# A change to a kernel

A Trainium2 kernel in raw Bass. Each change is traced through the code before it is run; then its result is given, and at the end why.

## The inputs

From the reference program:

~~~python
D_MODEL = 1024
BATCH = 1
SEQ = 512
DEPTH = 1
DEC_BATCH = 8
DEC_SEQ = 8
PAST_LEN = 2048
PAGE_SIZE = 128
A_GROUPS = ((128, 1), (512, 4), (2048, 16))
A_N_GROUPS = 3
A_HEADS = 8
A_HEAD_DIM = 64
A_WIDTH = A_HEADS * A_HEAD_DIM
A_STEPS = 128
A_BLOCK = 128
B_CHUNK = 128
B_GROUPS = 8
B_WIDTH = D_MODEL
B_GROUP_DIM = B_WIDTH // B_GROUPS
MOE_GROUPS = 4
MOE_EXPERTS_PER_GROUP = 4
MOE_EXPERTS = MOE_GROUPS * MOE_EXPERTS_PER_GROUP
MOE_TOP_K = 2
MOE_HIDDEN = 512
EPS = 1e-6
IN_COLS = 3 * A_N_GROUPS * A_WIDTH + 2 * B_WIDTH + 2 * D_MODEL
kernel_name = 'hybrid_dilated_attn_sgu_hmoe_step'
_drawn_inputs = setup_inputs
def setup_inputs(seed: int = 0) -> dict:
    key = jax.random.key(seed)
    ks = iter(jax.random.split(key, 40))
    def nrm(shape, scale):
        return jax.random.normal(next(ks), shape, jnp.float32) * scale
    L, D = DEPTH, D_MODEL
    x_prompt = nrm((BATCH, SEQ, D), 1.0)
    x_sample = nrm((DEC_BATCH, DEC_SEQ, D), 1.0)
    cache_kv_w128 = nrm((L, DEC_BATCH, min(A_GROUPS[0][0], PAST_LEN), 2, A_HEADS, A_HEAD_DIM), 1.0)
    cache_kv_w512 = nrm((L, DEC_BATCH, min(A_GROUPS[1][0], PAST_LEN), 2, A_HEADS, A_HEAD_DIM), 1.0)
    cache_kv_w2048 = nrm((L, DEC_BATCH, min(A_GROUPS[2][0], PAST_LEN), 2, A_HEADS, A_HEAD_DIM), 1.0)
    c_prompt = nrm((BATCH, D), 1.0)
    c_sample = nrm((DEC_BATCH, D), 1.0)
    return {
        'x_prompt': x_prompt,
        'x_sample': x_sample,
        'cache_kv_w128': cache_kv_w128,
        'cache_kv_w512': cache_kv_w512,
        'cache_kv_w2048': cache_kv_w2048,
        'c_prompt': c_prompt,
        'c_sample': c_sample,
        'w_ada': nrm((L, D, 6 * D), 0.5 * D ** -0.5),
        'b_ada': nrm((L, 6 * D), 0.02),
        'norm1_g': 1.0 + nrm((L, D), 0.05),
        'norm2_g': 1.0 + nrm((L, D), 0.05),
        'w_in': nrm((L, D, IN_COLS), D ** -0.5),
        'sgu_ln_g': 1.0 + nrm((L, B_WIDTH), 0.05),
        'sgu_ln_b': nrm((L, B_WIDTH), 0.02),
        'sgu_w': jnp.tril(nrm((L, B_GROUPS, B_CHUNK, B_CHUNK), B_CHUNK ** -0.5)),
        'sgu_b': 1.0 + nrm((L, B_GROUPS, B_CHUNK), 0.1),
        'w_pa': nrm((L, A_WIDTH, D), A_WIDTH ** -0.5),
        'w_pb': nrm((L, B_WIDTH, D), B_WIDTH ** -0.5),
        'w_o': nrm((L, D, D), D ** -0.5),
        'w_route_group': nrm((L, D, MOE_GROUPS), D ** -0.5),
        'b_route_group': nrm((L, MOE_GROUPS), 0.01),
        'w_route_expert': nrm((L, MOE_GROUPS, D, MOE_EXPERTS_PER_GROUP), D ** -0.5),
        'b_route_expert': nrm((L, MOE_GROUPS, MOE_EXPERTS_PER_GROUP), 0.01),
        'w_gate': nrm((L, MOE_EXPERTS, D, MOE_HIDDEN), D ** -0.5),
        'w_up': nrm((L, MOE_EXPERTS, D, MOE_HIDDEN), D ** -0.5),
        'w_down': nrm((L, MOE_EXPERTS, MOE_HIDDEN, D), MOE_HIDDEN ** -0.5),
        'normf_g': 1.0 + nrm((D,), 0.05),
        'w_ada_final': nrm((D, 2 * D), 0.5 * D ** -0.5),
        'b_ada_final': nrm((2 * D,), 0.02),
    }
def setup_inputs(seed=0):
    import zlib
    import numpy as np
    out = dict(_drawn_inputs(seed))
    spreads = {}
    factors = {'cache_kv_w128': 5.943,
     'cache_kv_w512': 2.905,
     'norm2_g': 3.394,
     'sgu_ln_b': 2.753,
     'sgu_b': 4.274,
     'b_route_group': 8.0,
     'b_route_expert': 8.0,
     'cache_kv_w2048': 4.329}
    for name, (base, spread) in spreads.items():
        noise = np.random.default_rng([zlib.crc32(name.encode()), seed]).standard_normal(out[name].shape)
        drawn = base * np.exp(spread * noise) if base else spread * noise
        out[name] = __import__('jax').numpy.asarray(drawn.astype(out[name].dtype))
    for name, factor in factors.items():
        out[name] = (out[name] * factor).astype(out[name].dtype)
    return out
~~~

## The kernel

This version passes the check below. Parts that the changes do not touch are left out, as marked.

~~~python
from contextlib import ExitStack
import numpy as np
import concourse.bass as bass
from concourse import mybir
F32 = mybir.dt.float32
F32R = mybir.dt.float32r
U32 = mybir.dt.uint32
ALU = mybir.AluOpType
ACT = mybir.ActivationFunctionType
AX = mybir.AxisListType
P = 128
D = 1024
KD = D // P
SEQ, NB, NT = 512, 8, 8
NS = NB * NT
TILES = 5
ROWS = [P] * 4 + [NS]
TOK = SEQ + NS
H, DH = 8, 64
AW = H * DH
# ... lines 21 to 23 left out
CH = 512
# ... lines 25 to 55 left out
def constants():
# ... lines 57 to 65 left out
    row = sample_row(r // H, r % H)
    put("dmask", P, np.zeros((P, AW)))
    put("seltok", P, np.zeros((P, NT)))
    c[row, CST["dmask"][0]:CST["dmask"][1]] = (r % H)[:, None] == np.arange(AW)[None, :] // DH
    c[row, CST["seltok"][0]:CST["seltok"][1]] = (r // H)[:, None] == np.arange(NT)[None, :]
# ... lines 71 to 87 left out
def prompt_bias():
    s = slopes()
    q, k = np.arange(P)[:, None], np.arange(P)[None, :]
    out = np.full((4, P, H, P), NEG, np.float32)
    for kind, g, dist, ok in ((0, 0, q + P - k, k >= q), (1, 0, q - k, k <= q), (2, 1, 4 * (q - k), k <= q),
                              (3, 2, 4 * (q - k), (k <= q) & ((q - k) % 4 == 0))):
        dist = dist.astype(np.float32)
        for hp in range(H):
# ... lines 96 to 99 left out
def sample_bias():
    s = slopes()
    out = np.zeros((P, 3, KEYS), np.float32)
    for g, dil in enumerate(DILS):
        for t in range(NT):
            for h in range(H):
# ... lines 106 to 133 left out
class Ring:
# ... lines 135 to 137 left out
        self.users, self.first = [], {}
        self.turn, self.at, self.before = list(range(len(banks))), [], []
    def stage(self, name, uses, user):
        self.first[name] = len(self.users)
        self.users += [user] * uses
        for _ in range(uses):
            b = self.turn.pop(0)
            self.turn.append(b)
            earlier = [m for m, used in enumerate(self.at) if used == b]
            self.before.append(earlier[-1] if earlier else None)
            self.at.append(b)
    def rotate(self, turn):
        self.turn = list(turn)
    def bank(self, m):
        return self.banks[self.at[m]]
    def wait_empty(self, pe, m):
        if self.before[m] is not None:
            self.wait_emptied(pe, self.before[m])
    def wait_emptied(self, eng, m):
        user = self.users[m]
        eng.wait_ge(self.emptied[user], self.users[:m + 1].count(user))
    def wait_filled(self, eng, m):
        eng.wait_ge(self.filled, m + 1)
    def done(self, m):
        return self.emptied[self.users[m]]
def build(nc, t, out):
    ctx = ExitStack()
    with ctx:
# ... lines 166 to 176 left out
        arena = ctx.enter_context(nc.sbuf_tensor("arena", [P, STAT0 + 672], F32))
# ... lines 178 to 207 left out
        h4_raw = at(HT0, KD, TOK)[:, :, SEQ:TOK]
        h4, h4_lo = parts(KEPT0, KEPT0 + KD * NS, KD, NS)
        mix = at(MIX0, TILES, D)
# ... lines 211 to 221 left out
        xc = at(WK0 + 7168, KD, SEQ)
        obP = [parts(WK0 + half * HALF, KEPT0 + half * HALF, 4, SEQ) for half in range(2)]
        ob4_raw = at(WK0 + SLOT, KD, NS)
        sguw = sgub = at(WK0 + 12288, H, P)
        sguT = at(WK0 + 13312, H, P)
        sgu_sum = at(WK0 + 5120, 2, CH)
        sguTs = at(WK0 + 14336, H, NS)
# ... lines 229 to 237 left out
        scs = [at(MIX0, H, 2 * P), at(MIX0 + 11264, H, 2 * P)]
        pT = at(MIX0 + 13312, 2, H, P)
        abias = at(MIX0 + 15360, 2, H, P)
# ... lines 241 to 301 left out
        ahead = [at(WK0 + 12288, 4, CH), at(TAIL0 + 2 * D, 4, CH)]
# ... lines 303 to 311 left out
        sgubT, sgubTs = stat[:, 640:648], stat[:, 648:656]
# ... lines 313 to 320 left out
        mm_filled, mm_act, mm_dve = sem("mm_filled"), sem("mm_act"), sem("mm_dve")
        tp_filled, tp_act, tp_dve = sem("tp_filled"), sem("tp_act"), sem("tp_dve")
        act_step, dve_step, pool_step = sem("act_step"), sem("dve_step"), sem("pool_step")
# ... lines 324 to 339 left out
        sgu_in, ln_in, lnvar, lnsqrt, vn_done, vout = (sem(n) for n in (
            "sgu_in", "ln_in", "lnvar", "lnsqrt", "vn_done", "vout"))
# ... lines 342 to 346 left out
            return [sem(f"{name}{n}") for n in range(2)]
        half_in = [sem(f"half_in{n}") for n in range(MOE_SLOTS)]
        ahead_in = pair("ahead_in")
        idx_in, xg_in, dest_in, y_out = pair("idx_in"), pair("xg_in"), pair("dest_in"), pair("y_out")
        x_filled, x_hi, x_lo, gate_read, gate_filled, sg_done, up_read, up_filled, ac_done = (sem(n) for n in (
            "x_filled", "x_hi", "x_lo", "gate_read", "gate_filled", "sg_done", "up_read", "up_filled", "ac_done"))
        at_filled, at_hi, at_lo, y0_filled, y1_filled, y0_out, y1_out, e_hi, e_lo = (sem(n) for n in (
            "at_filled", "at_hi", "at_lo", "y0_filled", "y1_filled", "y0_out", "y1_out", "e_hi", "e_lo"))
        sq3, var3, sqrt3, y_done, y_final = (sem(n) for n in ("sq3", "var3", "sqrt3", "y_done", "y_final"))
        yg_in = [sem(f"yg_in{i}") for i in range(TILES)]
        x2_done, y_zero, y_zeroed, spread_done, y_gathered, y_gated = (sem(n) for n in (
            "x2_done", "y_zero", "y_zeroed", "spread_done", "y_gathered", "y_gated"))
        pool_turn = sem("pool_turn")
        x1_in, x1_done, h2_done, rt_in, rt_exp_in, rt_exp, mask_done, rows_done, zero_out, tok_out = (
            sem(n) for n in ("x1_in", "x1_done", "h2_done", "rt_in", "rt_exp_in", "rt_exp", "mask_done", "rows_done",
                             "zero_out", "tok_out"))
        vn_scaled = sem("vn_scaled")
        mix_hi, mix_lo = sem("mix_hi"), sem("mix_lo")
        sgub_in, ob_hi, ob_lo = sem("sgub_in"), sem("ob_hi"), sem("ob_lo")
        sq2, var2, sqrt2 = sem("sq2"), sem("var2"), sem("sqrt2")
        h2_out, wrt_zero, shift_in = sem("h2_out"), sem("wrt_zero"), sem("shift_in")
        z_done, sqa = pair("z_done"), sem("sqa")
        lgT_filled, lgT_out, before_done = sem("lgT_filled"), sem("lgT_out"), sem("before_done")
        hot_done, hot_filled, slot_ready = sem("hot_done"), sem("hot_filled"), sem("slot_ready")
        kv_out, abias_in, scored, exped, oin_in, lse_dif, lse_exp, oc_done = (
            sem(n) for n in ("kv_out", "abias_in", "scored", "exped",
                             "oin_in", "lse_dif", "lse_exp", "oc_done"))
        mm = Ring([psum[:, b, :] for b in range(5)], mm_filled, mm_act, mm_dve)
        ada_bank = psum[:, 5, :]
        tp = Ring([psum[:, b, :] for b in (6, 7, 5)], tp_filled, tp_act, tp_dve)
        tp.rotate((0, 1))
        tp.stage("c", 2, "dve")
        tp.stage("h", 2 * TILES, "act")
        tp.stage("mod", 1, "dve")
        mm.stage("v", 2 * TILES, "act")
# ... lines 382 to 389 stand in the diff
        GT = [(g, i, [i - 1, i] if g == 0 and i else [i]) for g in range(3) for i in range(4)]
        for g in range(3):
            if g == 0:
                mm.stage("q0", TILES, "act")
            mm.stage(f"k{g}", TILES, "dve")
            mm.stage(f"w{g}", TILES, "act")
            tp.stage(f"qk{g}", 1 + TILES, "act")
            for i in range(6):
                if i < 4:
                    mm.stage(f"s{g}{i}", 2 * len(GT[4 * g + i][2]), "dve")
                if i == 5 and g < 2:
                    mm.stage(f"q{g + 1}", TILES, "act")
                if i >= 2:
                    tp.stage(f"p{g}{i - 2}", 2 * len(GT[4 * g + i - 2][2]), "act")
                    mm.stage(f"o{g}{i - 2}", 1, "dve")
        PT_AT = 11
        KT_USER = ["act", "dve"] * 6 + ["act"]
        tp.rotate((0, 1, 2))
        for b in range(NB + 2):
            if b < NB:
                for x in range(XT):
                    if b and x == PT_AT:
                        tp.stage(f"pt{b - 1}", 1, "dve")
                    tp.stage(f"kt{b}x{x}", 1, KT_USER[x])
                mm.stage(f"ss{b}", 1, "dve")
            if b >= 2:
                tp.stage(f"ot{b - 2}", 1, "act")
            if b == NB:
                mm.stage("ga0", TILES, "act")
                tp.stage(f"pt{b - 1}", 1, "dve")
            if 1 <= b <= NB:
                mm.stage(f"so{b - 1}", 1, "dve")
            if 1 <= b <= 4:
                tp.stage(f"o{b - 1}", 1, "act")
        mm.stage("ga1", TILES, "act")
        mm.stage("pa", 2 * TILES, "dve")
        tp.rotate((0, 1))
        THIRD_LAST = max(m for m, used in enumerate(tp.at) if used == 2)
        tp.stage("shift", 3, "dve")
        tp.stage("mix", 2, "dve")
        mm.stage("wo", 2 * TILES, "dve")
        Z_ORDER = [z for i in range(TILES + 2) for z in ([(i, 0)] if i < TILES else []) + ([(i - 2, 1)] if i >= 2 else [])]
        tp.stage("z", 2 * TILES, "act")
        mm.stage("lgT", TILES - 1, "act")
        mm.stage("rt", 1, "dve")
        tp.stage("pos", 1, "dve")
# ... lines 436 to 456 left out
        def put_chunks(name, last, w, js, between=None):
            for j, pair_ in zip(js, last):
                for m, h in zip(pair_, halves(w, j)):
                    put(name, [m], h)
                    split[-1] = True
                    if between is not None:
                        put_ada(between, 1)
        def paired(name, j):
            return name != "wo" and (name, j) not in (("v", 0), ("gb", 0))
        def columns_first(name):
            return name[0] in "qu" or name in ("gb", "pb", "ga0", "ga1")
        def tile_order(name, j):
            return (4, 0, 1, 2, 3) if paired(name, j) else (0, 1, 2, 3, 4)
        def bank_of(name, j, i):
            return mm.first[name] + TILES * j + tile_order(name, j).index(i)
        def projected(name, n=1):
            return [(bank_of(name, j, 0), mm.first[name] + TILES * j + TILES - 1) for j in range(n)]
# ... lines 474 to 484 left out
        put_chunks("gb", projected("gb", 2), w_in, [QKV // CH + 6 + j for j in range(2)])
        put_chunks("pb", projected("pb", 2), t["w_pb"][0], range(2))
        for g in range(3):
            for j, x in enumerate("qkw"):
                put_chunks(f"{x}{g}", projected(f"{x}{g}"), w_in, [3 * j + g], between=g + 1)
# ... lines 490 to 531 left out
        def wait_slot_read(eng, n):
            last = slot_last[n]
            if isinstance(last, tuple):
                eng.wait_ge(ada_read if last[0] == "ada" else tp_filled, last[1] + 1)
            else:
                eng.wait_ge(mm_filled, last + 1)
        def wait_samples_read(eng, n):
            if n in lead_of:
# ... lines 540 to 542 left out
                else:
                    mm.wait_filled(eng, bank_of(name, j, 4))
        def wait_keys_read(eng, n):
            b, x = divmod(n, XT)
            quad = [x < x1_ for _, x1_ in QUADS].index(True)
            if quad == 3:
                eng.wait_ge(mm_filled, mm.first[f"ss{b}"] + 1)
            else:
                eng.wait_ge(kt_read, 3 * b + quad + 1)
        def store_rows(eng, G):
            eng.wait_ge(ada_out, G + 1)
            for j in range(4):
                r, at_ = 4 * (G - 1) + j, 32 * j
                cols = slice((r % 6) * CH, (r % 6 + 1) * CH)
                eng.dma_start(modp[r // 6:r // 6 + 1, cols], row_a[at_:at_ + 1, :]).then_inc(row_out, 16)
                eng.dma_start(mods[r // 6].rearrange("(b t) n -> b t n", t=NT)[:, :, cols],
                              row_a[at_ + 1:at_ + 9, :].unsqueeze(1).to_broadcast([NB, NT, CH])).then_inc(row_out, 16)
# ... lines 560 to 566 left out
        def _(sp):
# ... lines 568 to 581 left out
            def load(w, e, at_, h):
                src = w[bass.ds(e, 1)] if at_ < 4 else w[bass.ds(e, 1), :, h * CH:(h + 1) * CH]
                src = src.rearrange("a (k p) n -> p (a k) n", p=P)
                src = src[:, 4 * h:4 * h + 4, :] if at_ < 4 else src
                sp.dma_start(expert_half(at_ + h)[0], src).then_inc(half_in[at_ + h], 16)
            for at_ in range(3):
                last = max(n for n in range(N_SLOTS) if n % SLOTS == at_)
                wait_slot_read(sp, last)
                load(t[("w_gate", "w_up")[at_ // 2]][0], 0, at_ - at_ % 2, at_ % 2)
            sp.wait_ge(mm_filled, mm.first["wo"] + 2 * TILES)
            for h in range(2):
                load(t["w_down"][0], 0, 4, h)
            sp.wait_ge(mm_filled, mm.first["lgT"] + TILES - 1)
            load(t["w_up"][0], 0, 2, 1)
            def next_pair(w, at_, read, n, e):
                for h in range(2):
                    sp.wait_ge(read[h], n)
                    load(w, e, at_, h)
            gate1 = t["w_gate"][0][1].rearrange("(k p) n -> p k n", p=P)
            sp.dma_start(ahead[0], gate1[:, 0:4, :]).then_inc(ahead_in[0], 16)
            sp.wait_ge(h2_out, 16 * TILES)
            sp.dma_start(ahead[1], gate1[:, 4:8, :]).then_inc(ahead_in[1], 16)
# ... lines 604 to 624 left out
        def _(pool):
# ... lines 626 to 651 left out
            pool.dma_start(stat[0:H, 384:512], t["sgu_b"][0]).then_inc(sgu_in, 16)
# ... lines 653 to 663 left out
            tp.wait_filled(pool, tp.first["sgu"] + 1)
            pool.dma_start(sgub, t["sgu_b"].rearrange("a g t -> a (g t)").partition_broadcast(P)).then_inc(sgub_in, 16)
            for i in range(TILES):
                add_shift(i, mix[:, i, :], lnb, vn_scaled, vn_done)
            pool.wait_ge(vn_done, TILES)
            pool.dma_start(out["sgu_v"], mix[0:NS, 4, :]).then_inc(vout, 16)
            for i in range(TILES):
                mm.wait_emptied(pool, bank_of("pb", 1, i))
                if i < 4:
                    pool.dma_start(mixd[:, i::4, :], mixc[:, i::4, :]).then_inc(mix_out, 16)
                else:
                    pool.dma_start(mixd4, mix[0:NS, 4, :]).then_inc(mix_out, 16)
            for g in range(3):
                if g == 0:
                    pool.wait_ge(mm_filled, mm.first["pb"] + 10)
                row_biases(g + 1)
                for kind in ((0, 1), (2,), (3,))[g]:
                    if kind < 2:
                        if kind == 0:
                            pool.wait_ge(mm_filled, mm.first["pb"] + 10)
# ... lines 684 to 698 left out
                for i in range(4):
                    if g == 2 and i == 3:
                        pool.wait_ge(mm_filled, mm.first["s23"] + 2)
# ... lines 702 to 710 left out
            for b in range(NB):
                if b >= 2:
                    pool.wait_ge(mm_filled, mm.first[f"so{b - 2}"] + 1)
# ... lines 714 to 716 left out
            pool.wait_ge(mm_filled, mm.first[f"ss{NB - 1}"] + 1)
# ... lines 718 to 731 left out
            pool.dma_start(mix[0:NS, 4, :], mixd4).then_inc(mix_back, 16)
# ... lines 733 to 800 left out
        def _(pe):
# ... lines 802 to 804 left out
            def transposes(first, u, n, pieces):
# ... lines 806 to 810 left out
                ins.then_inc(tp_filled, 1)
# ... lines 812 to 830 left out
            def project(name, lhs, j, g=0, ada_from=None, ahead=(None, None), at_=(1, 1), between=None):
                for half in range(2):
                    tiles = range(4) if paired(name, j) else range(TILES)
                    for i in tiles:
                        if i == at_[half] and ahead[half] is not None:
                            samples_product(*ahead[half], 1 - half)
                        half_product(name, lhs, j, g, half, i)
                        if between is not None:
                            between(half, i)
                    if ada_from is not None:
                        ada_step(g + 1, ada_from + half)
            def samples_product(name, j, lhs, half):
# ... lines 843 to 845 left out
                m = bank_of(name, j, 4)
# ... lines 847 to 852 left out
                ins.then_inc(samples_read if half == 0 else mm_filled, 1)
            def half_product(name, lhs, j, g, half, i):
# ... lines 855 to 857 left out
                m = bank_of(name, j, i)
                if half == 0:
                    mm.wait_empty(pe, m)
                if columns_first(name) and i < 4:
# ... lines 862 to 866 left out
                    if half == 1:
                        tally(mm_filled)
# ... lines 869 to 877 left out
                if half == 1:
                    tally(mm_filled)
            def turn_rows(rows):
# ... lines 881 to 885 left out
                ins.then_inc(tp_filled, 1)
# ... lines 887 to 897 left out
                    for half in range(2):
                        transposes(tp.first["h"], 2 * i + half, ROWS[i],
                                   [x0[0:ROWS[i], i, (4 * half + q) * P:(4 * half + q + 1) * P] for q in range(4)])
            turn_rows(modrow)
            H_PARTS = (hT, hT_lo)
            def first_rows(n):
                half_wait(n)
                _, w_hi, w_lo = half_slot(n)
                for i in range(4):
                    mm.wait_empty(pe, bank_of("v", 0, i))
                for k in range(4):
                    pe.wait_ge(h_lo, k + 1)
                    for i in range(4):
                        rows = slice(i * P, (i + 1) * P)
                        three_passes(mm.bank(bank_of("v", 0, i)), hT[:, k, rows], hT_lo[:, k, rows], w_hi[:, k, :],
                                     w_lo[:, k, :], k == 0, False)
            first_rows(S0["v"][0])
            pe.wait_ge(h4_lo_set, 1)
            half_product("v", H_PARTS, 0, 0, 0, 4)
            pe.wait_ge(h_lo, KD)
            for i in range(TILES):
                if i == 4:
                    samples_product("v", 1, h4_raw, 0)
                half_product("v", H_PARTS, 0, 0, 1, i)
            project("v", H_PARTS, 1, ahead=(("v", 1, h4_raw), ("u", 0, h4_raw)))
            pe.wait_ge(sgu_in, 32)
            for half in range(2):
                transposes(tp.first["sgu"], half, P, [sguw[:, 4 * half + k, :] for k in range(4)])
            transposes(tp.first["sgu"], 2, H, [stat[0:H, 384:512]])
            tp.wait_emptied(pe, tp.first["sgu"] + 2)
            m = tp.first["rep"]
            tp.wait_empty(pe, m)
            nc.tensor.matmul(tp.bank(m)[0:NS, 0:NS], c_("rep", NT), sguT[0:NT, :, 0:NT], start=True, stop=True)
            nc.tensor.matmul(tp.bank(m)[0:NS, NS:NS + H], c_("rep", NT), sgubT[0:NT, :],
                             start=True, stop=True).then_inc(tp_filled, 1)
# ... lines 933 to 958 stand in the diff
                if half == 1 and i == 1:
                    tp.wait_emptied(pe, tp.first["ob4"] + 1)
            project("gb", H_PARTS, 1, ahead=(("gb", 1, h4_raw), ("pb", 0, ob4_raw)), at_=(1, 2), between=ob4_turned)
            pe.wait_ge(ob_lo, 2)
            project("pb", None, 0, ahead=(("pb", 0, ob4_raw), ("pb", 1, ob4_raw)))
            project("pb", None, 1, ahead=(("pb", 1, ob4_raw), ("q0", 0, h4_raw)))
            def tile_scores(g, i, keys):
                for kk, kt in enumerate(keys):
                    for par in range(2):
                        m = mm.first[f"s{g}{i}"] + 2 * kk + par
                        mm.wait_empty(pe, m)
                        for j in range(4):
                            ins = nc.tensor.matmul(mm.bank(m)[:, j * P:(j + 1) * P],
                                                   qT[64 * par:64 * par + 64, j, i * P:(i + 1) * P],
                                                   kT[64 * par:64 * par + 64, j, kt * P:(kt + 1) * P],
                                                   start=True, stop=True)
                        ins.then_inc(mm_filled, 1)
            def tile_values(g, i, keys):
                nk = len(keys)
                pe.wait_ge(exped, 4 * g + i + 1)
                for kk in range(nk):
                    for par in range(2):
                        transposes(tp.first[f"p{g}{i}"], 2 * kk + par, P,
                                   [scs[i % 2][:, 4 * par + j, kk * P:(kk + 1) * P] for j in range(4)])
                if i == 0:
                    mm.wait_emptied(pe, mm.first[f"w{g}"] + TILES - 1)
                m = mm.first[f"o{g}{i}"]
                mm.wait_empty(pe, m)
                for hp in range(H):
                    h = head_of(hp)
                    if hp % 4 == 0:
                        tp.wait_emptied(pe, tp.first[f"p{g}{i}"] + 2 * (nk - 1) + hp // 4)
                    for kk, kt in enumerate(keys):
                        ins = nc.tensor.matmul(mm.bank(m)[:, h * DH:(h + 1) * DH], pT[:, kk, hp, :],
                                               vn[:, kt, h * DH:(h + 1) * DH], start=(kk == 0), stop=(kk == nk - 1))
                ins.then_inc(mm_filled, 1)
            def ahead_of(x, y):
                return ((x, 0, h4_raw), (y, 0, h4_raw) if y else None)
            project("q0", H_PARTS, 0, ada_from=0, ahead=ahead_of("q0", "k0"), at_=(3, 3))
            for g in range(3):
                project(f"k{g}", H_PARTS, 0, g=g, ada_from=2, ahead=ahead_of(f"k{g}", f"w{g}"), at_=(3, 3))
                project(f"w{g}", H_PARTS, 0, g=g, ada_from=4, ahead=ahead_of(f"w{g}", None), at_=(3, 3))
                mm.wait_emptied(pe, bank_of(f"q{g}", 0, 4))
# ... lines 1002 to 1017 left out
                if g < 2:
                    samples_product(f"q{g + 1}", 0, h4_raw, 0)
                tile_values(*tiles[2])
                if g < 2:
                    project(f"q{g + 1}", H_PARTS, 0, g=g + 1, ada_from=0, ahead=ahead_of(f"q{g + 1}", f"k{g + 1}"),
                            at_=(1, 3))
# ... lines 1024 to 1032 left out
            def turn_exponentials(b):
# ... lines 1034 to 1040 left out
                nc.tensor.transpose(bank[0:3 * NT, 3 * P:4 * P], pnew, c_("ident")).then_inc(tp_filled, 1)
            def quad_scores(b, quad):
# ... lines 1043 to 1057 left out
                ins.then_inc(mm_filled if quad == 3 else kt_read, 1)
# ... lines 1059 to 1070 left out
            def attend(b):
# ... lines 1072 to 1089 left out
                ins.then_inc(mm_filled, 1)
            def gather_heads(b):
# ... lines 1092 to 1097 left out
                ins.then_inc(tp_filled, 1)
            pe.wait_ge(ada_out, 4)
            for b in range(NB + 2):
                if b < NB:
                    scores(b)
                if b == NB:
                    samples_product("ga0", 0, h4_raw, 0)
                if b >= NB:
                    gather_heads(b - 2)
                if b == NB:
                    samples_product("ga0", 0, h4_raw, 1)
                    project("ga0", H_PARTS, 0)
# ... lines 1110 to 1112 left out
                if b == NB:
                    for half in range(2):
                        samples_product("ga1", 0, h4_raw, half)
# ... lines 1116 to 1118 left out
            project("ga1", H_PARTS, 0)
# ... lines 1120 to 1124 left out
            for c in range(2):
                if c == 1:
# ... lines 1127 to 1133 left out
                    ins.then_inc(tp_filled, 1)
                for i in range(TILES):
# ... lines 1136 to 1145 left out
                    ins.then_inc(mm_filled, 1)
# ... lines 1147 to 1150 left out
            nc.tensor.matmul(tp.bank(u)[0:NS, 20:40], c_("selmod", 9)[:, P:P + NS], shift_lg9, start=True, stop=True
                             ).then_inc(tp_filled, 1)
            for i in range(TILES):
                if i == 0:
                    pe.wait_ge(mix_lo, 1)
                if i == 1:
                    mm.wait_emptied(pe, mm.first["pa"] + TILES + 4)
                    for half in range(2):
                        transposes(tp.first["mix"], half, NS,
                                   [mix[0:NS, 4, (4 * half + k) * P:(4 * half + k + 1) * P] for k in range(4)])
                if i == 4:
                    tp.wait_emptied(pe, tp.first["mix"] + 1)
# ... lines 1163 to 1170 left out
            def routed(i):
# ... lines 1172 to 1183 left out
                ins.then_inc(mm_filled if i else lgT_filled, 1)
            def folded(i):
# ... lines 1186 to 1193 left out
                if i == TILES - 1:
                    ins.then_inc(mm_filled, 1)
# ... lines 1196 to 1221 left out
            nc.tensor.matmul(tp.bank(m)[:, 0:80], c_("before"), mask.rearrange("p i e -> p (i e)"), start=True, stop=False)
# ... lines 1223 to 1225 left out
            nc.tensor.matmul(tp.bank(m)[:, 80:96], c_("ones"), earlier[:, TILES, :], start=True, stop=True
                             ).then_inc(tp_filled, 1)
# ... lines 1228 to 1251 left out
            def hidden(par, bank, at_, h, split_to, done):
                pe.wait_ge(e_lo, split_to)
                _, w_hi, w_lo = expert_half(at_ + h)
# ... lines 1255 to 1315 left out
        def _(act):
            steps = [0]
            def own(ins):
                steps[0] += 1
                ins.then_inc(act_step, 1)
                act.wait_ge(act_step, steps[0])
# ... lines 1322 to 1358 left out
            for i in range(TILES):
                for half in range(2):
                    ks = slice(4 * half, 4 * half + 4)
                    turn_in(tp.first["h"], 2 * i + half, ROWS[i],
                            h_raw[:, ks, i * P:(i + 1) * P] if i < 4 else h4_raw[:, ks, :])
            split_to(S0["v"][0])
            tp.wait_emptied(act, tp.first["mod"])
            for k in range(KD):
                x = h_raw[:, k, 0:SEQ]
                own(nc.scalar.activation(x, x, ACT.Identity, scale=modT[:, 1, k, 0:1], bias=modT[:, 0, k, 0:1]))
                nc.scalar.activation(hT[:, k, 0:SEQ], x, ACT.Copy).then_inc(h_hi, 1)
                if k == KD // 2 - 1:
                    act.wait_ge(h4_set, 1)
                    nc.scalar.activation(h4, h4_raw, ACT.Copy).then_inc(h4_hi, 1)
                    split_to(S0["v"][1])
            split_to(S0["v"][3])
            def empty_tiles(name, j, dst, func, cols, scale=1.0, turned=None):
                for i in tile_order(name, j):
                    n = ROWS[i]
                    if i == 4 and paired(name, j):
                        empty_samples(bank_of(name, j, 4), dst[0:NS, 4, cols], func, scale)
                    elif turned is not None and i < 4:
                        empty(mm, bank_of(name, j, i), turned[:, cols.start // P + i, :], P, func, scale)
                    else:
                        empty(mm, bank_of(name, j, i), dst[0:n, i, cols], n, func, scale)
            for j in range(2):
                split_to(S0["v"][3] + 2 * j)
                empty_tiles("v", j, mix, ACT.Gelu_apprx_tanh, slice(j * CH, (j + 1) * CH))
            split_to(S0["u"][3])
            act.wait_ge(lnvar, 1)
            nc.scalar.activation(lnr, lnr, ACT.Sqrt).then_inc(lnsqrt, 1)
            for j in range(2):
                split_to(S0["u"][3] + 2 * j)
                empty_tiles("u", j, x0, ACT.Gelu_apprx_tanh, slice(j * CH, (j + 1) * CH), turned=xc)
            act.wait_ge(vout, 16)
            for j in range(2):
                split_to(S0["gb"][3] + 2 * j)
                empty_tiles("gb", j, mix, ACT.Sigmoid, slice(j * CH, (j + 1) * CH), turned=mixc)
                if j == 0:
# ... lines 1398 to 1404 stand in the diff
                empty_samples(bank_of(f"q{g}", 0, 4), qn4[0:NS, :], ACT.Copy, scale=DH ** -0.5)
                for i in range(4):
                    if i == 1:
                        split_to(S0[f"k{g}"][0])
                    m = bank_of(f"q{g}", 0, i)
                    dst, src = qT[:, i, :], mm.bank(m)
                    if g:
                        dst, src = dst.rearrange("p (r n) -> p n r", r=4), src.rearrange("p (n r) -> p n r", r=4)
                    empty(mm, m, dst, P, ACT.Copy, scale=DH ** -0.5, src=src)
            def exponentials(g, i, keys):
                nk, job, sc = len(keys), 4 * g + i, scs[i % 2]
                act.wait_ge(scored, job + 1)
                for hp in range(H):
                    ins = nc.scalar.activation(sc[:, hp, 0:nk * P], sc[:, hp, 0:nk * P], ACT.Exp,
                                               bias=oe[:, job % 3, AW + hp:AW + hp + 1],
                                               accum_out=oe[:, job % 3, AW + H + hp:AW + H + hp + 1])
                ins.then_inc(exped, 1)
            def turned(g, i, keys):
                for kk in range(len(keys)):
                    for par in range(2):
                        turn_in(tp.first[f"p{g}{i}"], 2 * kk + par, P, pT[:, kk, 4 * par:4 * par + 4, :])
            act.wait_ge(mix_out, 16 * TILES)
            copy_q(0)
            for g in range(3):
                split_to(S0[f"k{g}"][1])
                split_to(S0[f"w{g}"][1])
                if g:
                    act.wait_ge(kv_out, 16 * KV_OUTS[g - 1])
                empty_samples(bank_of(f"w{g}", 0, 4), vs[0:NS, g, :], ACT.Copy)
                for i in range(4):
                    empty(mm, bank_of(f"w{g}", 0, i), vn[:, i, :], P, ACT.Copy)
                turn_in(tp.first[f"qk{g}"], 0, NS, qTs[:, g, :, :])
                for i in range(TILES):
                    turn_in(tp.first[f"qk{g}"], 1 + i, ROWS[i],
                            kT[:, :, i * P:(i + 1) * P] if i < 4 else kTs[:, g, :, :])
# ... lines 1440 to 1490 left out
            for half in range(2):
                turn_hi(tp.first["mix"], half, NS, mix4[0][:, 4 * half:4 * half + 4, :])
# ... lines 1493 to 1535 left out
            def high(at_, loads):
                raw, hi, _ = expert_half(at_)
                act.wait_ge(half_in[at_], loads)
# ... lines 1539 to 1557 left out
            for at_ in range(2):
                high(at_, 16)
# ... lines 1560 to 1563 left out
            for at_ in range(2, 4):
                high(at_, 16)
# ... lines 1566 to 1569 left out
            def ahead_high(h):
                act.wait_ge(ahead_in[h], 16)
                act.wait_ge((gate_read, gate_filled)[h], 1)
                nc.scalar.activation(expert_half(h)[1], ahead[h], ACT.Copy).then_inc(e_hi, 1)
# ... lines 1574 to 1607 left out
        def _(dve):
            steps = [0]
            def own(ins):
                steps[0] += 1
                ins.then_inc(dve_step, 1)
                dve.wait_ge(dve_step, steps[0])
# ... lines 1614 to 1623 left out
            def turn_lo(first, u, n, hi, lo, copies=1):
                turned_by_act[0] += copies
                dve.wait_ge(turned_hi, turned_by_act[0])
                V.tensor_tensor(lo, tp.bank(first + u)[:, 0:4 * n].rearrange("p (k n) -> p k n", k=4), hi,
                                ALU.subtract).then_inc(tp_dve, 1)
# ... lines 1629 to 1634 left out
            V.tensor_copy(cT[:, :, 0:9], tp.bank(m)[:, 0:KD * 9].rearrange("p (k n) -> p k n", n=9)).then_inc(tp_dve, 1)
            tp.wait_filled(dve, m + 1)
            V.tensor_copy(gainT, tp.bank(m + 1)[:, 0:KD]).then_inc(tp_dve, 1)
# ... lines 1638 to 1655 left out
            ins.then_inc(tp_dve, 1)
# ... lines 1657 to 1664 left out
            rows4 = h4_raw.rearrange("p k (b t) -> p k b t", b=NB)
# ... lines 1666 to 1669 left out
            V.tensor_tensor(h4_lo, h4_raw, h4, ALU.subtract).then_inc(h4_lo_set, 1)
# ... lines 1671 to 1674 left out
            for half in range(2):
                m = tp.first["sgu"] + half
                tp.wait_filled(dve, m)
                V.tensor_tensor(sguT[:, 4 * half:4 * half + 4, :], tp.bank(m)[:, :].rearrange("p (g n) -> p g n", g=4),
                                c_("tril").unsqueeze(1).to_broadcast([P, 4, P]), ALU.mult).then_inc(tp_dve, 1)
            m = tp.first["sgu"] + 2
            tp.wait_filled(dve, m)
            V.tensor_copy(sgubT, tp.bank(m)[:, 0:H]).then_inc(tp_dve, 1)
            for i in (4, 0, 1, 2, 3):
                n = ROWS[i]
                if i == 2:
                    split_to(S0["u"][1])
                mm.wait_emptied(dve, bank_of("v", 1, i))
                for half in range(2):
                    ins = V.bn_stats(bns[0:n, i, 6 * half:6 * half + 6], mix[0:n, i, half * CH:(half + 1) * CH])
                own(ins)
                own(V.bn_aggr(mv[0:n, i, :], bns[0:n, i, :]))
                ins = V.tensor_scalar(lnr[0:n, i:i + 1], mv[0:n, i, 1:2], EPS, None, ALU.add)
            ins.then_inc(lnvar, 1)
            m = tp.first["rep"]
            tp.wait_filled(dve, m)
            V.tensor_copy(sgubTs[0:NS, :], tp.bank(m)[0:NS, NS:NS + H]).then_inc(dve_step, 1)
            steps[0] += 1
            V.tensor_tensor(sguTs[0:NS].rearrange("p g (b t) -> p g b t", b=NB),
                            tp.bank(m)[0:NS, 0:NS].rearrange("p (g t) -> p g t", g=H).unsqueeze(2).to_broadcast([NS, H, NB, NT]),
                            c_("blkt", NS).rearrange("p (b t) -> p b t", b=NB).unsqueeze(1).to_broadcast([NS, H, NB, NT]),
                            ALU.mult).then_inc(tp_dve, 1)
            dve.wait_ge(lnsqrt, 1)
            own(V.reciprocal(lnr, lnr))
            dve.wait_ge(ln_in, 32)
            for i in range(TILES):
                n = ROWS[i]
                v = mix[0:n, i, :]
                if i in (2, 4):
                    split_to(S0["u"][2 + i // 4])
                own(V.tensor_scalar(v, v, mv[0:n, i, 0:1], lnr[0:n, i:i + 1], ALU.subtract, ALU.mult))
                V.tensor_tensor(v, v, lng[0:n, :], ALU.mult).then_inc(vn_scaled, 1)
            split_to(S0["gb"][1])
# ... lines 1713 to 1733 stand in the diff
                dve.wait_ge(ob_hi, half + 1)
                V.tensor_tensor(obP[half][1], xc[:, 4 * half:4 * half + 4, :], obP[half][0], ALU.subtract).then_inc(ob_lo, 1)
                if half == 0:
                    split_to(S0["gb"][3])
            split_to(S0["pb"][0])
            for j in range(2):
                split_to(S0["pb"][1 + 2 * j])
                for i in tile_order("pb", j):
                    n = ROWS[i]
                    m = bank_of("pb", j, i)
                    x = mixc[:, 4 * j + i, :] if i < 4 else mix[0:n, i, j * CH:(j + 1) * CH]
                    if i == 1:
                        split_to((S0["pb"][2], S0["q0"][0])[j])
                    mm.wait_filled(dve, m)
                    mm.wait_emptied(dve, bank_of("gb", j, i))
                    for src, cols in quarters(m) if i == 4 else [(mm.bank(m), slice(0, CH))]:
                        ins = V.tensor_tensor(x[:, cols], src, x[:, cols], ALU.mult)
                    ins.then_inc(mm_dve, 1)
            def add_bias(g, i, keys):
                nk, job, sc = len(keys), 4 * g + i, scs[i % 2]
                if i >= 2:
                    tp.wait_filled(dve, tp.first[f"p{g}{i - 1}"] - 1)
                for kk in range(nk):
                    for par in range(2):
                        m = mm.first[f"s{g}{i}"] + 2 * kk + par
                        mm.wait_filled(dve, m)
                        kind = 0 if g == 0 and nk == 2 and kk == 0 else 1
                        V.tensor_tensor(sc[:, 4 * par:4 * par + 4, kk * P:(kk + 1) * P],
                                        mm.bank(m)[:, :].rearrange("p (j n) -> p j n", j=4),
                                        abias[:, kind, 4 * par:4 * par + 4, :], ALU.add).then_inc(mm_dve, 1)
                if job >= 3:
                    dve.wait_ge(o_out[job % 3], 16 * (job // 3))
                mm.wait_emptied(dve, mm.first[f"s{g}{i}"] + 2 * nk - 1)
                V.tensor_reduce(oe[:, job % 3, AW:AW + H], sc[:, :, 0:nk * P], AX.X, ALU.max,
                                negate=True).then_inc(scored, 1)
            def copy_out(g, i):
                m = mm.first[f"o{g}{i}"]
                mm.wait_filled(dve, m)
                V.tensor_copy(oe[:, (4 * g + i) % 3, 0:AW], mm.bank(m)[:, :]).then_inc(mm_dve, 1)
# ... lines 1773 to 1780 left out
            for g in range(3):
# ... lines 1782 to 1784 left out
                for i in tile_order(f"k{g}", 0):
                    n = ROWS[i]
                    m = bank_of(f"k{g}", 0, i)
# ... lines 1788 to 1792 left out
                    ins.then_inc(mm_dve, 1)
# ... lines 1794 to 1807 left out
            def group_differences():
                nm = oin.rearrange("p i (g n) -> p i g n", g=3)[:, :, :, AW:AW + H]
                dve.wait_ge(oin_in, 48)
                own(V.tensor_reduce(nmin, nm.rearrange("p i g h -> p i h g"), AX.X, ALU.min))
                V.tensor_tensor(fw, nm, nmin.unsqueeze(2).to_broadcast([P, 4, 3, H]), ALU.subtract).then_inc(lse_dif, 1)
            def group_weights():
                den = oin.rearrange("p i (g n) -> p i g n", g=3)[:, :, :, AW + H:AW + 2 * H]
# ... lines 1815 to 1818 left out
                own(V.tensor_tensor(fw, fw, nmin.unsqueeze(2).to_broadcast([P, 4, 3, H]), ALU.mult))
            def combine(i, step):
# ... lines 1821 to 1825 left out
                elif step == 3:
# ... lines 1827 to 1842 left out
            def place_exponentials(c):
# ... lines 1844 to 1850 left out
                for v in range(2):
                    ins = V.tensor_copy(pT2[:, v, :].rearrange("p (q x) -> p q x", q=4)[:, :, H * v:H * v + H],
                                        bank[:, 2 * P:3 * P].rearrange("p (q x) -> p q x", q=4)[:, :, H * v:H * v + H])
                ins.then_inc(tp_dve, 1)
# ... lines 1855 to 1859 left out
            for b in range(NB + 1):
                if b == NB:
                    split_to(S0["ga0"][1])
                if b < NB:
# ... lines 1864 to 1876 left out
                    V.tensor_tensor(ssc[:, b % 2, :, :], mm.bank(m)[:, 0:3 * KEYS].rearrange("p (g n) -> p g n", g=3),
                                    sbias, ALU.add).then_inc(mm_dve, 1)
# ... lines 1879 to 1903 left out
                if b >= 1:
# ... lines 1905 to 1909 left out
                    V.tensor_tensor(om, mm.bank(m), c_("dmask"), ALU.mult).then_inc(mm_dve, 1)
# ... lines 1911 to 1915 left out
            V.tensor_copy(shiftT, tp.bank(u)[:, 0:9 * KD].rearrange("p (k n) -> p k n", k=KD)).then_inc(tp_dve, 1)
# ... lines 1917 to 1921 left out
            for c in range(2):
                if c == 1:
                    tp.wait_filled(dve, u + 1)
                    V.tensor_tensor(shift_lg9, tp.bank(u + 1)[0:9, 0:20], brt[0:9, :], ALU.add).then_inc(tp_dve, 1)
                for i in range(TILES):
                    n = ROWS[i]
                    m = mm.first["pa"] + TILES * c + i
                    s_, x = (sgac[:, 4 * c + i, :], mixc[:, 4 * c + i, :]) if i < 4 else (
                        sga[0:n, i, c * CH:(c + 1) * CH], mix[0:n, i, c * CH:(c + 1) * CH])
                    mm.wait_filled(dve, m)
                    mm.wait_emptied(dve, bank_of(f"ga{c}", 0, i))
# ... lines 1933 to 1935 left out
                    V.tensor_tensor(x, x, s_, ALU.add).then_inc(mm_dve, 1)
# ... lines 1937 to 1950 left out
            V.tensor_copy(shift_lg[0:NS, 4, :], tp.bank(u + 2)[0:NS, 20:40]).then_inc(tp_dve, 1)
            for half in range(2):
                ks = slice(4 * half, 4 * half + 4)
                turn_lo(tp.first["mix"], half, NS, mix4[0][:, ks, :], mix4[1][:, ks, :])
# ... lines 1955 to 1970 left out
            for j in range(2):
# ... lines 1972 to 1975 left out
                for i in range(TILES):
# ... lines 1977 to 1980 left out
                    V.tensor_tensor(gt_tmp[0:n, :], mm.bank(m)[0:n, :], mod[0:n, 2, s, j * CH:(j + 1) * CH],
                                    ALU.mult).then_inc(mm_dve, 1)
# ... lines 1983 to 1997 left out
            V.tensor_tensor(lg, mm.bank(m)[:, 0:20 * TILES].rearrange("p (i n) -> p i n", i=TILES),
                            rs.unsqueeze(2).to_broadcast([P, TILES, 20]), ALU.mult).then_inc(mm_dve, 1)
# ... lines 2000 to 2047 left out
            def low(at_, made, raw=None):
                slot_raw, hi, lo = expert_half(at_)
# ... lines 2050 to 2061 left out
            V.tensor_copy(rounds_u, rounds_f).then_inc(tp_dve, 1)
# ... lines 2063 to 2096 left out
            for at_ in range(2, 4):
                low(at_, at_ + 7)
# ... lines 2099 to 2109 left out
            expert(0, 0, ahead)
# ... lines 2111 to 2157 left out
_OUTS = [(1, SEQ, D), (NB, NT, D)] + [(1, 1, min(w, SEQ), 2, H, DH) for w in WINS] + [(1, NB, NT, 2, H, DH)] * 3 + [
# ... lines 2159 to 2180 left out
~~~

## The check

Each version is built for the chip and then run in the instruction-level simulator with its race detector on. The run must end, and the outputs must be finite and agree with the reference within bounds. A version can fail by a data race, a semaphore race, a deadlock, NaN or inf, wrong values, a read of memory that it has not written, or a refusal by the build. The simulator fills memory that was never written with NaN and refuses most reads of bytes that still belong to an earlier tile.

## Change 1, to the kernel above

~~~diff
--- before.py
+++ after.py
@@ -382,8 +382,8 @@
         tp.stage("sgu", 3, "dve")
         tp.stage("rep", 1, "dve")
         mm.stage("u", 2 * TILES, "act")
-        mm.stage("sgu", H, "dve")
-        mm.stage("sgu4", 2, "dve")
+        tp.stage("mixed", H, "dve")
+        tp.stage("mixed4", 2, "dve")
         tp.stage("ob4", 2, "act")
         mm.stage("gb", 2 * TILES, "act")
         mm.stage("pb", 2 * TILES, "dve")
@@ -933,26 +933,33 @@
             project("u", H_PARTS, 0, ahead=(("u", 0, h4_raw), ("u", 1, h4_raw)), at_=(1, 2))
             project("u", H_PARTS, 1, ahead=(("u", 1, h4_raw), None))
             tp.wait_emptied(pe, tp.first["rep"])
-            for g in range(H):
-                m = mm.first["sgu"] + g
-                mm.wait_empty(pe, m)
+            def mixed(g):
+                m = tp.first["mixed"] + g
+                tp.wait_empty(pe, m)
                 for i in range(4):
                     if g == 0:
                         pe.wait_ge(vn_done, i + 1)
-                    ins = nc.tensor.matmul(mm.bank(m)[:, i * P:(i + 1) * P], mix[:, i, g * P:(g + 1) * P], sguT[:, g, :],
+                    ins = nc.tensor.matmul(tp.bank(m)[:, i * P:(i + 1) * P], mix[:, i, g * P:(g + 1) * P], sguT[:, g, :],
                                            start=True, stop=True)
-                ins.then_inc(mm_filled, 1)
-            pe.wait_ge(vn_done, TILES)
-            for half in range(2):
-                m = mm.first["sgu4"] + half
-                mm.wait_empty(pe, m)
-                for k in range(4):
-                    g = 4 * half + k
-                    ins = nc.tensor.matmul(mm.bank(m)[0:NS, k * P:(k + 1) * P], sguTs[0:NS, g, :],
-                                           mix[0:NS, 4, g * P:(g + 1) * P], start=True, stop=True)
-                ins.then_inc(mm_filled, 1)
-            project("gb", H_PARTS, 0, ahead=(None, ("gb", 1, h4_raw)), at_=(4, 4))
-            mm.wait_emptied(pe, mm.first["sgu4"] + 1)
+                ins.then_inc(tp_filled, 1)
+            def mixed_samples():
+                pe.wait_ge(vn_done, TILES)
+                for half in range(2):
+                    m = tp.first["mixed4"] + half
+                    tp.wait_empty(pe, m)
+                    for k in range(4):
+                        g = 4 * half + k
+                        ins = nc.tensor.matmul(tp.bank(m)[0:NS, k * P:(k + 1) * P], sguTs[0:NS, g, :],
+                                               mix[0:NS, 4, g * P:(g + 1) * P], start=True, stop=True)
+                    ins.then_inc(tp_filled, 1)
+            def mixed_between(half, i):
+                if half == 0 and i < 4:
+                    mixed(2 * i)
+                    mixed(2 * i + 1)
+                elif half == 0:
+                    mixed_samples()
+            project("gb", H_PARTS, 0, ahead=(None, ("gb", 1, h4_raw)), at_=(4, 4), between=mixed_between)
+            tp.wait_emptied(pe, tp.first["mixed4"] + 1)
             for half in range(2):
                 transposes(tp.first["ob4"], half, NS, [x0[0:NS, 4, (4 * half + k) * P:(4 * half + k + 1) * P] for k in range(4)])
             def ob4_turned(half, i):
@@ -1398,7 +1405,7 @@
                     for half in range(2):
                         turn_in(tp.first["ob4"], half, NS, ob4_raw[:, 4 * half:4 * half + 4, :])
                     for half in range(2):
-                        mm.wait_emptied(act, mm.first["sgu"] + 4 * half + 3)
+                        tp.wait_emptied(act, tp.first["mixed"] + 4 * half + 3)
                         nc.scalar.activation(obP[half][0], xc[:, 4 * half:4 * half + 4, :], ACT.Copy).then_inc(ob_hi, 1)
             split_to(S0["q0"][1])
             def copy_q(g):
@@ -1713,21 +1720,21 @@
             dve.wait_ge(sgub_in, 16)
             dve.wait_ge(vn_scaled, TILES)
             for g in range(H):
-                m = mm.first["sgu"] + g
-                mm.wait_filled(dve, m)
+                m = tp.first["mixed"] + g
+                tp.wait_filled(dve, m)
                 s = sgu_sum[:, g % 2, :]
-                own(V.tensor_tensor(s.rearrange("p (i t) -> p i t", i=4), mm.bank(m).rearrange("p (i t) -> p i t", i=4),
+                own(V.tensor_tensor(s.rearrange("p (i t) -> p i t", i=4), tp.bank(m).rearrange("p (i t) -> p i t", i=4),
                                     sgub[:, g, :].unsqueeze(1).to_broadcast([P, 4, P]), ALU.add))
-                V.tensor_tensor(xc[:, g, :], s, xc[:, g, :], ALU.mult).then_inc(mm_dve, 1)
+                V.tensor_tensor(xc[:, g, :], s, xc[:, g, :], ALU.mult).then_inc(tp_dve, 1)
             for half in range(2):
-                m = mm.first["sgu4"] + half
-                mm.wait_filled(dve, m)
+                m = tp.first["mixed4"] + half
+                tp.wait_filled(dve, m)
                 for k in range(4):
                     g = 4 * half + k
                     u = x0[0:NS, 4, g * P:(g + 1) * P]
-                    ins = V.scalar_tensor_tensor(out=u, in0=mm.bank(m)[0:NS, k * P:(k + 1) * P], scalar=sgubTs[0:NS, g:g + 1],
+                    ins = V.scalar_tensor_tensor(out=u, in0=tp.bank(m)[0:NS, k * P:(k + 1) * P], scalar=sgubTs[0:NS, g:g + 1],
                                                  in1=u, op0=ALU.add, op1=ALU.mult)
-                ins.then_inc(mm_dve, 1)
+                ins.then_inc(tp_dve, 1)
             split_to(S0["gb"][2])
             dve.wait_ge(y_zeroed, 16 * (2 * TOK // P))
             for half in range(2):
~~~

### Trace

1. The diff, hunk by hunk.
   - Staging: `sgu` (8) and `sgu4` (2) leave the `mm` ring and become `mixed` and `mixed4` on the `tp` ring.
   - PE: the mixing products become `mixed(g)` and `mixed_samples()`. They write `tp.bank(m)`, increment `tp_filled`, and run inside `project("gb", ..., 0)` through `between=mixed_between`. The wait before the `ob4` transposes moves to `mixed4`.
   - ACT: the wait before `obP[half][0]` becomes `tp.wait_emptied(act, tp.first["mixed"] + 4 * half + 3)`.
   - DVE: the `xc` loop and the sample loop wait on `tp_filled`, read `tp.bank(m)` and increment `tp_dve`.

2. Ring arithmetic. On `mm`, `v` is 0..9 and `u` is 10..19. Removing ten entries from a five-bank ring leaves every later bank number unchanged, and `gb` now starts at 20 instead of 30. On `tp` with turn (0,1): c 0..1, h 2..11, mod 12, sgu 13..15, rep 16, mixed 17..24, mixed4 25..26, ob4 27..28. Ten added entries keep the parity. Later waits are computed from `users`, `first` and `THIRD_LAST`, so no printed literal goes stale.

3. Are the `tp` banks free when `mixed` starts? `mixed(0)` is entry 17, and its predecessor on the bank is 15 (`sgu`+2, DVE). `mixed(1)` is 18, predecessor 16 (`rep`). `tp.wait_emptied(pe, tp.first["rep"])` still stands above. `mixed(2)` waits for DVE to empty 17, and `mixed(7)` = 24 waits for 22. `mixed4` waits for 23 and 24. `ob4` entries 27 and 28 follow 25 and 26, guarded as well by `tp.wait_emptied(pe, tp.first["mixed4"] + 1)`. DVE consumes 17..26 in the order PE fills them. No collision in banks 6 and 7.

4. Can the interleaving hang? `mixed(2)` needs DVE to drain `mixed(0)`. DVE reaches that loop after `split_to(S0["gb"][1])`, `sgub_in` and `vn_scaled`. PE needs `vn_done`, which Pool raises after `vn_scaled` and the bias tiles. None of these printed waits needs a `gb` product to be complete. ACT's `vout` wait needs no `gb` product either. The slots' own waits are in omitted lines; the printed ones show no cycle.

5. Can ACT overwrite `mix` while PE still reads it in `mixed`? ACT writes `mix`/`mixc` in `empty_tiles("gb", 0, ...)` after `mm_filled`, and `half_product` increments that only at `half == 1`. All `mixed` calls fall in `half == 0`. The Trainium skill's tensor engine page says matmuls start and complete in program order, so the first `gb` fill follows every mixing product. Tile 4 is also covered by `act.wait_ge(vout, 16)`. Closed.

6. The PE accumulators: `gb` half 0 leaves partial sums in banks 0..4 while `mixed` writes banks 6 and 7. Clearing of written-bits is per bank and quadrant, so `start=True` in bank 6 or 7 leaves the `gb` groups alone.

7. Next, who writes `xc` before DVE executes `V.tensor_tensor(xc[:, g, :], s, xc[:, g, :], ALU.mult)`? ACT does, in `empty_tiles("u", j, x0, ..., turned=xc)`, with target `turned[:, cols.start // P + i, :]`. For j=0 that is `xc[0..3]`; for j=1 tiles 0..3 fill `xc[4..7]`. `paired("u", 1)` is true, so the order is (4, 0, 1, 2, 3): entries 15 (tile 4), 16 (tile 0, `xc[4]`), 17 (tile 1, `xc[5]`), 18 (tile 2, `xc[6]`), 19 (tile 3, `xc[7]`).

8. Before the change, what ordered DVE behind these writes? PE's `mm.wait_empty` for `sgu`+0..4 (entries 20..24) waited for 15..19 emptied by ACT. By `sgu`+4 all of `u` was out, and each fill carried that order to DVE. `tp.wait_empty` carries only DVE's own history for entries 15..22, so this link is gone. What remains is the wait of the surrounding `gb` products.

9. The remaining waits, by hand. `("gb", 0)` is not paired, so tiles run 0..4 at entries 20..24, each waiting in `half_product` with `if half == 0: mm.wait_empty(pe, m)`. `between(half, i)` is called after that product.
   - i=0: 20 waits for 15, meaning ACT count 16, all of u j=0 and tile 4. Then `mixed(0)`, `mixed(1)`: `xc[0]`, `xc[1]` are written.
   - i=1: 21 waits for 16. Then g=2, 3: written.
   - i=2: 22 waits for 17, so `xc[4]` and `xc[5]` are written. Then g=4, 5: covered exactly.
   - i=3: 23 waits for 18, so `xc[6]` is written. Then g=6 is covered, but g=7 needs entry 19, tile 3.
   - i=4: 24 waits for 19. This comes after `mixed(7)` in PE's order.

10. Does anything else order DVE's g=7 step after ACT's emptying of entry 19? DVE's `split_to(S0["gb"][1])` depends on ACT splits; ACT reaches them at `split_to(S0["u"][3] + 2 * j)` with j=1, before `empty_tiles("u", 1)`, so they precede the write in question. `sgub_in` is a DMA issued by Pool, and `vn_scaled` is DVE's own. Pool's `vn_done` has no printed dependence on ACT's `u` output. `lnsqrt` comes before all of `u` on ACT. `mixed(7)`'s `tp.wait_empty` is for entry 22, DVE's own work on `xc[5]`. The internals of `half_product` are partly omitted, but its bank wait is printed and names the own bank only. No edge is left for `xc[:, 7, :]`: ACT's write and DVE's read and write are unordered.

11. Remaining places. Samples: `x0[0:NS, 4, :]` comes from u tile 4 of both halves; entry 15 is awaited before any `mixed`, so it holds. `obP`: ACT's wait covers DVE entries through `mixed`+3 and +7. DVE reading PSUM with a single PSUM tensor input stays legal, as before. The `h4` area under `obP[..][1]` is written only after ACT emptied gb j=0.

12. Weighing. Banks, counts and progress hold. The one fault is the lost order on `xc[:, 7, :]`, off by one tile: `mixed(7)` runs ahead of the `gb` tile 4 wait that would have covered it. On a typical schedule ACT may finish tile 3 in time, so the values may well be right, yet a detector of unordered accesses would flag ACT against DVE. The forecast is a data race in SBUF.

Verdict before the run: it fails with a data race (chance of passing: 9 in 100).

### Result

The version failed with a data race.

~~~text
RaceCondition: Single-core race (core 0)
READ(arena) without proper synchronization with prior op WRITE(arena) which is Activation instruction #68, but this READ is only synchronized with Activation instructions through #67.
Prior Instruction I-6781 : ACT Activation wait:S[mm_filled]>=20 out=[dt.float32@arena_set+41472:[[51704, 128], [1, 512]]] in=[dt.float32@psum_set+2048:[[4096, 128], [1, 512]], 0, 1, 0] func=ActivationFunctionType.Gelu_apprx_tanh  update:S[mm_act]++1
Current Instruction I-7918 : DVE TensorTensor wait:S[dve_step]>=28 out=[dt.float32@arena_set+41472:[[51704, 128], [1, 512]]] in=[dt.float32@arena_set+36352:[[51704, 128], [1, 512]], dt.float32@arena_set+41472:[[51704, 128], [1, 512]]] op=AluOpType.mult  update:S[tp_dve]++1
~~~

## Trying a fix

Steps 7 to 10 found this fault. The race on xc[:, 7, :] is between ACT's write I-6781, which waits for mm_filled>=20 and so empties entry 19, and DVE's multiply I-7918 at +41472, ordered only through Activation #67, one short of #68.

~~~diff
--- before.py
+++ after.py
@@ -1723,4 +1723,6 @@
                 m = tp.first["mixed"] + g
                 tp.wait_filled(dve, m)
+                if g == H - 1:
+                    mm.wait_emptied(dve, bank_of("u", 1, 3))
                 s = sgu_sum[:, g % 2, :]
                 own(V.tensor_tensor(s.rearrange("p (i t) -> p i t", i=4), tp.bank(m).rearrange("p (i t) -> p i t", i=4),
~~~

The added wait asks for mm_act at 20, the count that I-6781 itself raises, so DVE's last step follows ACT's write; earlier steps stay covered by entries 20 to 23. ACT's emptying of u needs nothing from this DVE loop, so no cycle is likely, and ACT alone raises mm_act, in order. No count moves. What remains is a second fault hidden in left-out slot or split lines. Chance of passing: 88 in 100.

The patched version passed the check.

The run confirms that one DVE wait, at g=7 alone, closes the race and that the build and simulator find no second fault, hang or wrong value; the patched version was not run on a chip. The patch cures the fault and keeps the whole change. The wait also holds the g=7 bias add, which reads no `xc`; it could stand after that add, before the multiply.

## Why change 1 failed

The rule that decides the case, from the Trainium skill's architecture overview, is that engines order only through semaphores, and unsynchronised access to one memory is a real hazard.

Before the change, the mixing products held `mm` entries 20 to 29. `mm.wait_empty(pe, m)` for entry 24 waited until ACT had emptied 19, and the fill carried that order to DVE before g=7. A chip could read stale `xc` or lose the product; not run.

The trace in hindsight. The forecast was right, and for the reported cause. Step 9 decided it, and step 10 found no other edge. Recounted, the `tp` entries 17 to 26 and the `mm` entries 15 to 24 hold. Steps 4 and 10 rested partly on left-out lines, the bodies of `split_to` and the slot waits. The message settles the part of step 10 that matters. One clause of step 5 is false for the PE's reads: `vout` shows only that Pool's store of tile 4 of `mix` has ended, not that `mixed_samples` has read it. The program order of the matmuls covers those reads, so the step's conclusion holds. The patched version keeps the interleaving and passes, which supports step 4's finding of no hang and step 5's on `mix`, in the simulator only.

To carry over. When products move from one bank ring to another, list what data order the old ring's bank-empty waits carried to the consumer besides bank reuse. Then check every index of each buffer that the consumer reads or writes against the waits that remain; here only the last one was left uncovered.
